# A change to a kernel

A Trainium2 kernel in raw Bass. Each change is traced through the code before it is run; then its result is given, and at the end why.

## The inputs

From the reference program:

~~~python
D_MODEL = 1024
BATCH = 1
SEQ = 256
DEPTH = 2
HEAD_DIM = 64
CHUNK = 64
FOX_HEADS = 4
FOX_BLOCK = 128
GLA_HEADS = 4
GLA_LOWRANK = 16
GLA_TAU = 16.0
RET_HEADS = 4
ROPE_THETA = 10000.0
SSD_HEADS = 8
SSD_GROUPS = 2
SSD_STATE = 64
SSD_CONV = 4
SSD_INNER = SSD_HEADS * HEAD_DIM
SSD_CONV_CH = SSD_INNER + 2 * SSD_GROUPS * SSD_STATE
FOX_W = FOX_HEADS * HEAD_DIM
GLA_W = GLA_HEADS * HEAD_DIM
RET_W = RET_HEADS * HEAD_DIM
N_BRANCH = 4
FFN_HIDDEN = ((8 * D_MODEL + 3 * 256 - 1) // (3 * 256)) * 256
NORM_EPS = 1e-6
IN_SPLITS = (FOX_W, FOX_W, FOX_W, FOX_HEADS,
             GLA_W, GLA_W, GLA_W, GLA_LOWRANK, GLA_W,
             RET_W, RET_W, RET_W, RET_W,
             SSD_INNER, SSD_CONV_CH, SSD_HEADS,
             N_BRANCH * D_MODEL)
N_IN = sum(IN_SPLITS)
GRID_W = 64
CTX_LEN = 256
N_MIXERS = 4
N_MOD = 9
D_FF = 2816
EPS = 1e-6
ROPE_BASE = 10000.0
ROPE_DIM = 64
Q_BLOCK = 128
NEG_INF = -1e30
MLA_HEADS = 8
MLA_Q_RANK = 512
MLA_KV_RANK = 256
NA_KH = 8
def setup_inputs(seed=0):
    out = dict(first_inputs(seed))
    for name, value in second_inputs(seed + 1).items():
        if name != "x":
            out[name + "_2"] = value
    return out
def setup_inputs(seed=0):
    import zlib
    import numpy as np
    out = dict(_drawn_inputs(seed))
    spreads = {}
    factors = {'ln2': 3.012,
     'fox_qn': 8.0,
     'fox_kn': 8.0,
     'gla_b': 2.96,
     'gla_norm': 5.442,
     'ret_norm': 6.031,
     'ssd_conv_b': 6.034,
     'ssd_norm': 3.913,
     'ctx_2': 3.469,
     'mod_b_2': 4.761,
     'norm_g_2': 8.0,
     'final_norm_g_2': 2.799,
     'mla_q_norm_2': 8.0,
     'mla_kv_norm_2': 8.0,
     'mla_w_uq_2': 3.53,
     'swa_sink_2': 8.0}
    for name, (base, spread) in spreads.items():
        noise = np.random.default_rng([zlib.crc32(name.encode()), seed]).standard_normal(out[name].shape)
        drawn = base * np.exp(spread * noise) if base else spread * noise
        out[name] = jnp.asarray(drawn.astype(out[name].dtype))
    for name, factor in factors.items():
        out[name] = (out[name] * factor).astype(out[name].dtype)
    return out
~~~

## The kernel

This version passes the check below. Parts that the changes do not touch are left out, as marked.

~~~python
from contextlib import ExitStack, contextmanager
import numpy as np
import concourse.bass as bass
from concourse import mybir
F32 = mybir.dt.float32
F32R = mybir.dt.float32r
I32 = mybir.dt.int32
ALU = mybir.AluOpType
ACT = mybir.ActivationFunctionType
AX_X = mybir.AxisListType.X
P = 128
D = 1024
KT = D // P
SEQ = 256
TT = SEQ // P
CTX = 256
BOTH = SEQ + CTX
DEPTH = 2
# ... lines 19 to 23 left out
FF = 2816
FT = FF // P
# ... lines 26 to 28 left out
MOD_T = N_MOD * KT
# ... lines 30 to 32 left out
MLA_SCALE = float((128 + 64) ** -0.5)
SWA_SCALE = 0.125
# ... lines 35 to 38 left out
FF_PARTS = ((0, 8), (8, 15), (15, FT))
# ... lines 40 to 45 left out
OPEN = {"proj": 3, "ffi": 3, "down": 3, "qkv": 3, "gate": 0, "wo": 1, "mlao": 1, "swao": 1}
# ... lines 47 to 115 left out
    for tag, lots_, is_split in order:
# ... lines 117 to 124 left out
LOTS, RAW, SPLIT = stage_table()
# ... lines 126 to 132 left out
    def made(self, sem, key, inc=1):
        self.count[sem] = self.count.get(sem, 0) + inc
        assert (sem, key) not in self.event, (sem, key)
# ... lines 136 to 138 left out
def build(nc, old, x_in, ctx_in, pos_in, const_in, const1_in, par_in, w_proj, w_gate, w_up, w_out, ffn_in1, ffn_out1,
          mod_w, c_in, ffn_in2, ffn_out2, w_down, w_uq, w_ukv, w_mla_o, w_qkv, w_swa_o, out):
    plan = Plan(old)
    with ExitStack() as ctx:
# ... lines 143 to 147 left out
        def mark(name, key, inc=1):
            plan.made(name, key, inc)
            return sem(name), inc
        def done(name, key):
            if old is not None and (name, key) in old.alias:
                name, key = "free", old.alias[name, key]
            if name == "free":
                name = f"bank{bank_index.get(key, 0)}_free"
            return sem(name), plan.value(name, key)
# ... lines 157 to 163 left out
        def bank_free(key):
            b = ring["n"] % RING
            ring["n"] += 1
            plan.banks[key] = b
            name = f"bank{b}_free"
            before = plan.count.get(name, 0)
            plan.made(name, key)
            return sem(name), before
        def bank_of(key):
            return psum[:, bank_index.get(key, 0), :]
        def freed(key, name=None, event=None):
            assert key not in plan.taken, key
            plan.taken.add(key)
            if name:
                plan.alias[name, event] = key
            return sem(f"bank{bank_index.get(key, 0)}_free"), 1
# ... lines 180 to 186 left out
        psum = ctx.enter_context(nc.psum_tensor("psum", [P, 8, 512], F32))[:, :, :]
# ... lines 188 to 190 left out
        X = sb("X", [P, KT, BOTH])
        h_at = place["at"]
        HHI = sb("HHI", [P, KT, BOTH], F32R)
        b1_at = place["at"]
        HLO = sb("HLO", [P, KT, BOTH], F32R)
# ... lines 196 to 206 left out
        R = sb("R", [P, BOTH])
        const = sb("const", [P, N_CONST])
        par = sb("par", [P, N_PAR])
        MODS = sb("MODS", [P, DEPTH, MOD_T, 2])
        NAS = sb("NAS", [P, DEPTH, 3 * KT, 2])
# ... lines 212 to 230 left out
        def carve(parts, start=0):
            views, at = {}, start
            for name, *shape in parts:
                size = int(np.prod(shape))
                v = arena[:, at:at + size]
                if len(shape) == 2:
                    v = v.rearrange("p (a b) -> p a b", a=shape[0])
                elif len(shape) == 3:
                    v = v.rearrange("p (a b c) -> p a b c", a=shape[0], b=shape[1])
                views[name] = v
                at += size
            assert at <= ARENA, at
            views["end"] = at
            return views
# ... lines 245 to 257 left out
        d1 = carve([("XDT", TT, 512), ("CZ", 2, SEQ), ("CB", 2, CAUSAL),
                    ("L", SSD_HEADS, CAUSAL), ("OD", 4, SEQ), ("OQ", 4, SEQ)], m1["end"])
        d2 = carve([("DX", 1, SEQ), ("DA", 1, SEQ), ("DL", 1, SEQ), ("CS", 1, SEQ), ("NCS", 1, SEQ), ("AE", 1, 1)],
                   small["end"])
# ... lines 262 to 267 stand in the diff
        T1, SQ1 = (carve([("b", KT, SEQ)], at)["b"] for at in (m1["end"], m1["end"] + 6144))
        T2, SQA = (carve([("b", KT, BOTH)], at)["b"] for at in (0, KT * BOTH))
        mg = carve([("tmp", 4, 512)], m1["end"] + 8192)["tmp"]
        def first(tag):
            return tag[0] in ("n1", "n2")
        def h_of(tag):
# ... lines 274 to 279 stand in the diff
                    ("VM", 4, 1024), ("CQ", 6, BOTH), ("PTX", 4, SEQ), ("PTC", 2, SEQ), ("NM", 1, 8), ("RS", 1, 8), ("RC", 1, 8)])
        n = MLA_H * BOTH + 4 * BOTH + 4 * SEQ
        b2.update({k: v for k, v in carve([("SQ2", 6, BOTH)], n).items() if k != "end"})
        n += MLA_H * BOTH + BOTH + 5 * SEQ
        b2.update({k: v for k, v in carve([("RM", 2, BOTH)], n).items() if k != "end"})
# ... lines 285 to 311 left out
        def lo_ready(tag, k):
            return sem("weights_lo"), SPLIT_AT[tag, k] + 1
        def lot_done(tag, k):
            return done("filled", ("lot", tag, k))
        def lot_event(ins, tag, k):
            ins.then_inc(*mark("filled", ("lot", tag, k)))
# ... lines 318 to 324 left out
        def split_blocks(tag, j, k, c):
            s = split_slot(tag, j)
            return tuple(w[:, s, 0:k * c].rearrange("p (k c) -> p k c", k=k) for w in (whi, wlo))
# ... lines 328 to 340 left out
        def _(sp):
# ... lines 342 to 348 left out
            def ffo(tag, w):
                stream(sp, tag, lambda j: w[j // 3][:, FF_PARTS[j % 3][0] * P:FF_PARTS[j % 3][1] * P],
                       lambda j: (FF_PARTS[j % 3][1] - FF_PARTS[j % 3][0]) * P)
            for l in range(DEPTH):
                stream(sp, f"proj{l}", tiles(w_proj[l]))
                if l == 0:
                    sp.dma_start(const1[:, :], const1_in).then_inc(*mark("const1_loaded", 0, 16))
                    sp.dma_start(CROW.rearrange("p s k -> p (s k)"), c_in.to_broadcast([P, 2 * D])).then_inc(*mark("c_loaded", 0, 16))
# ... lines 357 to 359 left out
                if l == DEPTH - 1:
                    sp.wait_ge(*done("merged_t", (l, KT - 1)))
                    sp.dma_start(X[:, :, SEQ:BOTH], ctx_in).then_inc(*mark("ctx_loaded", 0, 16))
# ... lines 363 to 368 left out
                    stream(sp, "down", tiles(w_down))
                    stream(sp, "uq", tiles(w_uq))
                    stream(sp, "ukv", tiles(w_ukv))
                    stream(sp, "mlao", tiles(w_mla_o))
                else:
                    stream(sp, "qkv", tiles(w_qkv))
# ... lines 375 to 377 left out
            sp.wait_ge(*done("normed", ("final", KT - 1)))
# ... lines 379 to 384 left out
        def _(pe):
            ident, ones, heads64 = cst("ident"), cst("ones"), cst("heads64")
            mm = pe.matmul
            def head_row(heads, h, n):
                return cst("ident", heads)[:, h:h + 1].to_broadcast([heads, n])
            def norm_sum(tag, n):
# ... lines 391 to 396 stand in the diff
                return mm(out_, w[1], a[0], start=False, stop=stop)
            def open_wide(tag, keys, widths, h, ready):
                for j, key in enumerate(keys):
                    pe.wait_ge(*lo_ready(tag, j))
                    pe.wait_ge(*bank_free(key))
                for c in range(KT):
                    pe.wait_ge(*ready(c))
                    for j, (key, n) in enumerate(zip(keys, widths)):
                        w = split_blocks(tag, j, KT, P)
                        last = mm3(bank_of(key)[:, 0:n], (w[0][:, c, :], w[1][:, c, :]), (h[0][:, c, 0:n], h[1][:, c, 0:n]),
# ... lines 407 to 412 stand in the diff
                return last
            def dense_lot(tag, k, n, h):
                pe.wait_ge(*lo_ready(tag, k))
                w = split_blocks(tag, k, KT, P)
                pe.wait_ge(*bank_free((tag, k)))
                lot_event(tile3(bank_of((tag, k)), w, h, n), tag, k)
            def dense(tag, n, h, ready):
                first = OPEN[tag.rstrip("0123456789")]
# ... lines 421 to 430 stand in the diff
                        pe.wait_ge(*done("hidden", (tag, b - 1)))
                    w = split_blocks(tag_out, k, b - a, P)
                    tkey = (tag, "o", k // 3)
                    if k % 3 == 0:
                        pe.wait_ge(*bank_free(tkey))
                    bank = bank_of(tkey)
                    for c in range(a, b):
# ... lines 438 to 443 stand in the diff
                    if part == 0:
                        pe.wait_ge(*bank_free(keys + (tt,)))
                    bank = bank_of(keys + (tt,))
# ... lines 447 to 451 left out
            def project(l):
                tag, h = f"proj{l}", h_of(("n1", l))
                open_wide(tag, [("p", l, name) for name in PROJ_LOTS[:OPEN["proj"]]], [SEQ] * OPEN["proj"], h, lambda c: done("h_ready", (("n1", l), c)))
                for j, name in enumerate(PROJ_LOTS):
# ... lines 456 to 458 left out
                    pe.wait_ge(*lo_ready(tag, j))
                    if "." in name:
                        last = values3(("p", l, name[:2]), tag, j, int(name[3]), TT, h)
                    else:
                        key = ("p", l, name)
                        pe.wait_ge(*bank_free(key))
                        last = tile3(bank_of(key), split_blocks(tag, j, KT, P), h, SEQ)
                    lot_event(last, tag, j)
            def head_sums(key, src, wait, n=512):
                pe.wait_ge(*done(*wait))
                pe.wait_ge(*bank_free(key))
                bank = bank_of(key)
                mm(bank[:, 0:n], heads64, flat(src), start=True, stop=True).then_inc(*mark("filled", key))
            def fox_pe(l, j):
# ... lines 473 to 476 left out
                if FOX_SCORES <= j < FOX_SCORES + HEADS:
# ... lines 478 to 481 left out
                    for qt in range(TT):
                        nk, q = P * (qt + 1), slice(qt * P, qt * P + P)
                        pe.wait_ge(*bank_free(("fs", l, h, qt)))
# ... lines 485 to 605 left out
            def ssd_pe(l):
# ... lines 607 to 625 left out
                for g in range(2):
                    pe.wait_ge(*bank_free(("cb", l, g)))
# ... lines 628 to 632 left out
                for h in range(SSD_HEADS):
                    pe.wait_ge(*bank_free(("sg", l, h)))
# ... lines 635 to 640 left out
                pe.wait_ge(*bank_free(("yss", l)))
# ... lines 642 to 646 left out
            def merge_pe(l):
# ... lines 648 to 651 left out
                for b in range(10 * KT):
# ... lines 653 to 656 left out
                    half = int(c >= 4)
                    key = ("up", l, m, half)
                    if c in (0, 4):
                        pe.wait_ge(*bank_free(key))
# ... lines 661 to 667 left out
                    elif b % 8 == 7:
                        lot_event(last, tag, j)
                dense(f"wo{l}", SEQ, h_of(("n1", l)), lambda c: done("merged", (l, c)))
            def turned(key, event, src):
                pe.wait_ge(*done(*event))
# ... lines 673 to 679 stand in the diff
                    bank = bank_of(("mss", part))
                    for k in range(a, b):
                        last = mm(bank, ones, b2["SQ2"][:, k, :], start=(k == a), stop=(k == b - 1))
# ... lines 683 to 685 left out
                for j in range(6):
                    pe.wait_ge(*loaded("uq", j))
                    w = raw_blocks("uq", j, 8, P)
                    for t in range(2):
                        key = ("uq", 2 * j + t)
                        pe.wait_ge(*bank_free(key))
# ... lines 692 to 696 left out
                for j in range(2):
                    pe.wait_ge(*loaded("ukv", j))
                    w = raw_blocks("ukv", j, 8, P)
                    for t in range(4):
                        key = ("kn", 4 * j + t)
                        pe.wait_ge(*bank_free(key))
# ... lines 703 to 708 left out
                for half in range(2):
                    pe.wait_ge(*loaded("ukv", 2 + half))
                    w = raw_blocks("ukv", 2 + half, 2, 512)
                    for kt in range(4):
                        key = ("mv", kt, half)
                        pe.wait_ge(*bank_free(key))
# ... lines 715 to 722 left out
                def scores(h):
                    p, i = slice(HD * (h % 2), HD * (h % 2) + HD), h // 2
                    KA, KR = b2["KA"][p, 0, :], b2["KR"][p, 0, :]
                    for qt in range(4):
                        pe.wait_ge(*bank_free(("ms", h, qt)))
# ... lines 728 to 740 left out
                def transposes(h):
                    for qt in range(4):
                        nk = 4 if qt < 2 else 2
                        pe.wait_ge(*done("mla_p", (h, qt)))
                        pe.wait_ge(*bank_free(("mt", h, qt)))
# ... lines 746 to 749 left out
                def attend(h):
                    pe.wait_ge(*done("mla_pt", (h, 3)))
                    pe.wait_ge(*bank_free(("mo", h)))
# ... lines 753 to 759 left out
                scores(0)
                for h in range(MLA_H):
                    transposes(h)
# ... lines 763 to 772 stand in the diff
                        last = tile3(bank_of(("sq", j)), split_blocks("qkv", j, KT, P), (HHI, HLO), SEQ)
                    else:
                        last = values3(("sv",), "qkv", j, j - 10, 4, (HHI, HLO))
                    lot_event(last, "qkv", j)
# ... lines 777 to 783 stand in the diff
                pe.wait_ge(*done("swa_kr", 1))
                def scores(t):
                    pe.wait_ge(*done("swa_qx", t))
                    for qt in range(2):
                        q = slice(qt * P, qt * P + P)
                        banks = []
                        for i in range(2):
                            pe.wait_ge(*bank_free(("ws", 2 * t + i, qt)))
# ... lines 792 to 803 left out
                def transposes(t):
                    for h in (2 * t, 2 * t + 1):
                        for qt in range(2):
                            pe.wait_ge(*done("swa_p", (h, qt)))
                            pe.wait_ge(*bank_free(("wt", h, qt)))
# ... lines 809 to 812 left out
                def attend(t):
                    pe.wait_ge(*bank_free(("wo2", t)))
# ... lines 815 to 835 left out
            for l in range(DEPTH):
                norm_sum(("n1", l), SEQ)
                project(l)
                gla_pe(l)
                ret_pe(l)
# ... lines 841 to 855 stand in the diff
            A = act.activation
            one, eps = cst("one"), cst("eps")
            def square(tag, n, t):
                A(sq_of(tag)[:, t, 0:n], X[:, t, 0:n], ACT.Square).then_inc(*mark("squares", (tag, t)))
            def split(tag, k):
                i = SPLIT_AT[tag, k]
                if i >= SLOTS:
                    act.wait_ge(*lot_done(*SPLIT[i - SLOTS]))
                act.wait_ge(*loaded(tag, k))
                A(whi[:, i % SLOTS, :], wring[:, raw_slot(tag, k), :], ACT.Copy).then_inc(sem("weights_hi"), 1)
            def split_ahead(tag, k):
                if ahead(tag, k):
# ... lines 868 to 881 stand in the diff
                out_ = flat(out_)
                A(out_, bank[:, 0:n], ACT.Ln, bias=eps, scale=1.0 / count).then_inc(*freed(bank_key))
                act.wait_ge(*done("free", bank_key))
                A(out_, out_, ACT.Exp, scale=-0.5).then_inc(*mark(name, key))
            def ffn(tag_in, tag_out, tag, n, norm, norm_n):
                hi, _, S_ = hid_of(tag)
                for j in range(FT):
                    k, slot = 2 * j + 1, j % 2
                    act.wait_ge(*lot_done(tag_in, k))
                    A(S_[:, slot, 0:n], bank_of((tag_in, k))[:, 0:n], ACT.Silu).then_inc(*freed((tag_in, k), "silu", (tag, j)))
                    split_ahead(tag_in, k - 1)
                    split_ahead(tag_in, k)
# ... lines 894 to 906 stand in the diff
                    if name in PROJ_ACT:
                        dst, key = PROJ_ACT[name], ("p", l, name)
                        act.wait_ge(*lot_done(tag, j))
# ... lines 910 to 924 left out
            def gate_step(l, before, part=None):
                for k in GATE_LOTS[before] if part is None else [GATE_LOTS[before][part]]:
                    act.wait_ge(*lot_done(f"gate{l}", k))
# ... lines 928 to 930 left out
            def softplus_parts(ax, src, name, key, wait):
# ... lines 932 to 934 left out
                A(ax, ax, ACT.Ln, bias=cst("one", ax.shape[0]), scale=1.0).then_inc(*mark(name, key))
            def fox_act(l, j):
                if j == FOX_SQUARES:
                    act.wait_ge(*done("fox_pj", (l, 3)))
                    A(t1["A0"], PJ[:, FQ:FQ + 4, :], ACT.Square).then_inc(*mark("fox_sq", l))
# ... lines 940 to 1032 left out
            def mla_act():
# ... lines 1034 to 1062 left out
                def exps(h):
                    for qt in range(4):
# ... lines 1065 to 1069 left out
                        ins = A(mla_pr(h, qt), bank[:, 0:nk], ACT.Exp, bias=b2["NM"][:, 0, i:i + 1],
                                scale=MLA_SCALE, accum_out=b2["RS"][:, 0, i:i + 1])
# ... lines 1072 to 1089 left out
            def swa_act():
# ... lines 1091 to 1100 left out
                def exps(t):
                    for h in (2 * t, 2 * t + 1):
                        for qt in range(2):
# ... lines 1104 to 1107 left out
                            A(b3["PR"][:, i, :], bank, ACT.Exp, bias=b3["NM"][:, 0, i:i + 1],
                                        scale=SWA_SCALE, accum_out=b3["RS"][:, 0, i:i + 1]).then_inc(*freed(("ws", h, qt), "swa_e", (h, qt)))
                            A(b3["ES"][:, 0, i:i + 1], prm("sink", 0)[:, h:h + 1], ACT.Exp,
                                   bias=b3["NM"][:, 0, i:i + 1]).then_inc(*mark("swa_es", (h, qt)))
                exps(0)
                exps(1)
                for t in range(8):
# ... lines 1115 to 1126 left out
                    A(HHI[:, t, 0:SEQ], bank[:, 0:SEQ], ACT.Copy).then_inc(*mark("swa_ohi", t))
            def norm_hi(tag, n, l=None, n3=None):
                hi, _, T = h_of(tag)
                for k in range(KT):
                    act.wait_ge(*done("normed", (tag, k)))
                    if l is None:
                        ins = A(hi[:, k, 0:n], T[:, k, 0:n], ACT.Copy)
                    else:
                        for s in range(n // SEQ):
                            w = slice(s * SEQ, s * SEQ + SEQ)
                            ins = A(hi[:, k, w], T[:, k, w], ACT.Identity, bias=MODS[:, l, 3 * n3 * KT + k, s:s + 1], scale=1.0)
                    ins.then_inc(*mark("h_hi", (tag, k)))
# ... lines 1139 to 1149 left out
            for l in range(DEPTH):
# ... lines 1151 to 1161 left out
                residual(f"wo{l}", ("n2", l), SEQ)
                rsqrt(R[:, 0:SEQ], ("ss", ("n2", l)), SEQ, D, "factor", ("n2", l))
                norm_hi(("n2", l), SEQ)
                if l:
                    act.wait_ge(*done("ctx_loaded", 0))
# ... lines 1167 to 1182 stand in the diff
        def _(dve):
            v = dve
            TTN, TS, STT = dve.tensor_tensor, dve.tensor_scalar, dve.scalar_tensor_tensor
            half, half8, quarter = cst("half"), cst("half8"), cst("quarter")
            ln = lambda ins: link(dve, "dve_step", ins)
            def angles():
                v.wait_ge(*done("pos_loaded", 0))
                T = [PJ[:, i, :] for i in range(4)]
# ... lines 1191 to 1204 left out
            def split(tag, k):
                v.wait_ge(*hi_ready(tag, k))
                i = split_slot(tag, k)
                TTN(wlo[:, i, :], wring[:, raw_slot(tag, k), :], whi[:, i, :].bitcast(F32), ALU.subtract).then_inc(sem("weights_lo"), 1)
                if (tag, k) in MOD_BEHIND:
                    mod_lot(*divmod(MOD_BEHIND[tag, k], MOD_T))
            def split_ahead(tag, k):
                if ahead(tag, k):
                    split(*ahead(tag, k))
            def mod_lot(l, t):
# ... lines 1215 to 1233 left out
                for i in both:
# ... lines 1235 to 1237 left out
                    elif c in (2, 8):
                        ins = TS(MODS[:, l, chunk, i], MODS[:, l, chunk, i], 0.5, None, ALU.mult)
                if c % 3 == 1 or c in (2, 8):
                    ln(ins)
            def add_square(tag, n, t):
# ... lines 1243 to 1248 stand in the diff
                    if n3 is None:
                        ins = STT(T[:, k, 0:n], X[:, k, 0:n], col(name, l, k), R[:, 0:n], ALU.mult, ALU.mult)
                    else:
                        for s in range(n // SEQ):
                            w = slice(s * SEQ, s * SEQ + SEQ)
                            ins = STT(T[:, k, w], X[:, k, w], NAS[:, l, n3 * KT + k, s:s + 1], R[:, w], ALU.mult, ALU.mult)
                    ins.then_inc(*mark("normed", (tag, k)))
                def rest(k):
                    v.wait_ge(*done("h_hi", (tag, k)))
                    if n3 is None:
                        ins = TTN(lo[:, k, 0:n], T[:, k, 0:n], hi[:, k, 0:n].bitcast(F32), ALU.subtract)
                    else:
                        for s in range(n // SEQ):
                            w = slice(s * SEQ, s * SEQ + SEQ)
                            ins = STT(lo[:, k, w], T[:, k, w], MODS[:, l, 3 * n3 * KT + k, s:s + 1], hi[:, k, w].bitcast(F32),
                                      ALU.add, ALU.subtract)
                    ins.then_inc(*mark("h_ready", (tag, k)))
                v.wait_ge(*done("factor", tag))
                for k in range(KT + 1):
                    if k < KT:
                        scaled(k)
                    if k >= 1 and tag != "final":
                        rest(k - 1)
            def project(l):
                tag = f"proj{l}"
                for j, name in enumerate(PROJ_LOTS):
                    key = ("p", l, name)
                    if name in PROJ_DVE:
                        dst = PROJ_DVE[name]
                        v.wait_ge(*lot_done(tag, j))
                        v.tensor_copy(PJ[:, dst, :], bank_of(key)[:, 0:SEQ]).then_inc(*freed(key, ("fox_pj", "gla_pj", "ret_pj")[dst // 4], (l, dst % 4)))
                    elif name == "misc":
                        v.wait_ge(*lot_done(tag, j))
                        bank = bank_of(key)
                        TS(small["FX"][0:HEADS, 0, :], bank[0:HEADS, 0:SEQ], col("fox_bf", l, 0, HEADS), None, ALU.add).then_inc(*mark("fox_fx", l))
                        v.tensor_copy(small["GLR"][0:LOWRANK, 0, :], bank[32:32 + LOWRANK, 0:SEQ]).then_inc(*mark("glr", l))
                        TS(d2["DX"][0:SSD_HEADS, 0, :], bank[64:64 + SSD_HEADS, 0:SEQ], col("dt_bias", l, 0, SSD_HEADS), None,
                           ALU.add).then_inc(*freed(key, "ssd_dx", l))
                    elif name[3:] == "1":
                        b = PROJ_V[name[:2]]
                        v.wait_ge(*lot_done(tag, j))
# ... lines 1290 to 1316 left out
                    ln(v.tensor_tensor_scan(CC, cst("ones", HEADS)[:, 0:1].to_broadcast([HEADS, SEQ]), FX, 0.0, ALU.mult, ALU.add))
# ... lines 1318 to 1340 left out
            def gla_dve(l):
# ... lines 1342 to 1386 left out
                S = g1["S"]
# ... lines 1388 to 1439 left out
                ln(v.tensor_tensor_scan(CS, cst("ones", SSD_HEADS)[:, 0:1].to_broadcast([SSD_HEADS, SEQ]), DA, 0.0, ALU.mult, ALU.add))
# ... lines 1441 to 1456 left out
            def ssd_dve(l):
# ... lines 1458 to 1473 left out
                for h in range(SSD_HEADS):
# ... lines 1475 to 1479 left out
                    TTN(d1["L"][:, h, :], d1["L"][:, h, :], d1["CB"][:, h // 4, :], ALU.mult).then_inc(*mark("ssd_w", (l, h)))
                gate_step(l, "yo")
                for t in range(4):
                    v.wait_ge(*done("filled", ("yo", l, t)))
                    bank = bank_of(("yo", l, t))
                    STT(d1["OD"][:, t, :], XC[:, t, :], col("ssd_d", l, t), bank[:, 0:SEQ], ALU.mult, ALU.add).then_inc(*freed(("yo", l, t)))
                    dve.wait_ge(*done("free", ("yo", l, t)))
                    v.wait_ge(*done("silu_gate", (l, 4 + t)))
                    TTN(d1["OD"][:, t, :], d1["OD"][:, t, :], SG[:, 4 + t, :], ALU.mult).then_inc(*mark("ssd_od", (l, t)))
# ... lines 1489 to 1493 left out
            def merge_dve(l):
                gate_step(l, "up")
                for m in range(KT):
# ... lines 1497 to 1507 left out
                    TTN(a[:, 0:SEQ], a[:, 0:SEQ], a[:, SEQ:512], ALU.add).then_inc(*mark("merged_t", (l, m)))
# ... lines 1509 to 1515 left out
                residual(f"wo{l}", ("n2", l))
            def merged_lo(l, m):
                v.wait_ge(*done("merged_hi", (l, m)))
# ... lines 1519 to 1531 stand in the diff
                    return
                for s in range(n // SEQ):
                    w = slice(s * SEQ, s * SEQ + SEQ)
                    ins = STT(X[:, m, w], bank[:, w], MODS[:, l, coef * KT + m, s:s + 1], X[:, m, w], ALU.mult, ALU.add)
                ins.then_inc(*freed(key, "x_ready", event))
            def ffn(tag_in, tag_out, tag, n, norm, norm_n, coef=None, l=0):
                hi, lo, S_ = hid_of(tag)
                for j in range(FT):
                    k, slot, up = 2 * j + 1, j % 2, (tag_in, 2 * j)
                    v.wait_ge(*done("silu", (tag, j)))
                    TTN(S_[:, slot, 0:n], S_[:, slot, 0:n], bank_of(up)[:, 0:n], ALU.mult).then_inc(*freed(up, "hid_t", (tag, j)))
                    split_ahead(tag_in, k - 1)
                    split_ahead(tag_in, k)
# ... lines 1545 to 1560 stand in the diff
                for j in range(4):
                    TS(kz[:, 2 * j:2 * j + 2, :], kr, quarter[:, j:j + 1], None, ALU.mult).then_inc(*mark(name, j))
            def turn(dst, src, key, a, b):
                v.wait_ge(*done("filled", key))
                TTN(a, src, cst("cos2"), ALU.mult)
                TTN(b, bank_of(key)[:, 0:SEQ], cst("sin2"), ALU.mult).then_inc(*freed(key))
                v.wait_ge(*done("free", key))
                return TTN(dst, a, b, ALU.add)
            def mla_dve():
# ... lines 1570 to 1573 left out
                for t in range(6):
                    v.wait_ge(*done("mla_r", t // 4))
                    g = col("q_norm", 0, t) if t < 4 else col("kv_norm", 0, t - 4)
                    STT(b2["CQ"][:, t, :], b2["CQ"][:, t, :], g, b2["RM"][:, t // 4, :], ALU.mult, ALU.mult).then_inc(*mark("mla_c", t))
# ... lines 1578 to 1657 left out
            for l in range(DEPTH):
# ... lines 1659 to 1662 left out
                gla_dve(l)
                ret_dve(l)
                ssd_dve(l)
# ... lines 1666 to 1679 stand in the diff
def constants():
    t, t1 = np.zeros((P, N_CONST), np.float32), np.zeros((P, N_CONST1), np.float32)
    def put(name, v):
# ... lines 1683 to 1711 left out
def kernel(**inputs):
# ... lines 1713 to 1723 left out
    def halved(w):
        return asc(w.reshape(P, 2, SLOT).transpose(1, 0, 2))
# ... lines 1726 to 1792 left out
    ffo = lambda w: asc(w.reshape(FT, P, KT, P).transpose(2, 1, 0, 3)).reshape(KT, P, FT * P)
# ... lines 1794 to 1826 left out
~~~

## The check

Each version is built for the chip and then run in the instruction-level simulator with its race detector on. The run must end, and the outputs must be finite and agree with the reference within bounds. A version can fail by a data race, a semaphore race, a deadlock, NaN or inf, wrong values, a read of memory that it has not written, or a refusal by the build. The simulator fills memory that was never written with NaN and refuses most reads of bytes that still belong to an earlier tile.

## Change 1, to the kernel above

~~~diff
--- before.py
+++ after.py
@@ -262,6 +262,7 @@
         HIDHI = sb("HIDHI", [P, FT, BOTH], F32R, at=arena_at)
         HIDLO = sb("HIDLO", [P, FT, BOTH], F32R, at=arena_at + FT * BOTH)
         S = carve([("S", 2, BOTH)], 2 * FT * BOTH)["S"]
+        NORMED = carve([("S", 4, SEQ)], 2 * FT * BOTH)["S"]
         HIDHI1 = sb("HIDHI1", [P, FT, SEQ], F32R, at=arena_at)
         HIDLO1 = sb("HIDLO1", [P, FT, SEQ], F32R, at=arena_at + FT * SEQ)
         S1 = carve([("S", 2, SEQ)], 2 * FT * SEQ)["S"]
@@ -274,6 +275,12 @@
             return (HHI1, HLO1, T1) if first(tag) else (HHI, HLO, T2)
         def sq_of(tag):
             return SQ1 if first(tag) else SQA if tag[0] == "b2" else SQ
+        def halved(tag):
+            return tag[0] in ("b0", "b1") or tag == ("b2", 0)
+        def seqs(s_):
+            return slice(s_ * SEQ, s_ * SEQ + SEQ)
+        def halves_of(tag):
+            return (1, 0) if tag == ("b0", 0) else (0, 1)
         def hid_of(tag):
             return (HIDHI1, HIDLO1, S1) if first(tag) else (HIDHI, HIDLO, S)
         b2 = carve([("QN", MLA_H, BOTH), ("QR", 4, BOTH), ("QX", 4, SEQ), ("KN", MLA_H, BOTH), ("KA", 1, BOTH), ("KR", 1, SEQ), ("TMP", 4, SEQ),
@@ -391,6 +398,10 @@
                 pe.wait_ge(*bank_free(("ss", tag)))
                 pe.wait_ge(*done("sq_sum", (tag, KT - 1)))
                 mm(bank_of(("ss", tag))[:, 0:n], ones, R[:, 0:n], start=True, stop=True).then_inc(*mark("filled", ("ss", tag)))
+            def half_sum(tag, s_):
+                pe.wait_ge(*bank_free(("ss", tag, s_)))
+                pe.wait_ge(*done("sq_sum", (tag, s_, KT - 1)))
+                mm(bank_of(("ss", tag, s_))[:, 0:SEQ], ones, R[:, seqs(s_)], start=True, stop=True).then_inc(*mark("filled", ("ss", tag, s_)))
             def mm3(out_, w, a, start, stop):
                 mm(out_, w[0], a[0], start=start, stop=False)
                 mm(out_, w[0], a[1], start=False, stop=False)
@@ -407,6 +418,22 @@
                                    c == 0, c == KT - 1)
                         if c == KT - 1:
                             lot_event(last, tag, j)
+            def open_halves(tag, keys, norm):
+                one_, two = halves_of(norm)
+                for j, key in enumerate(keys):
+                    pe.wait_ge(*lo_ready(tag, j))
+                    pe.wait_ge(*bank_free(key))
+                for s_ in (one_, two):
+                    for c in range(KT):
+                        pe.wait_ge(*done("h_ready", (norm, s_, c)))
+                        for j, key in enumerate(keys):
+                            w = split_blocks(tag, j, KT, P)
+                            last = mm3(bank_of(key)[:, seqs(s_)], (w[0][:, c, :], w[1][:, c, :]),
+                                       (HHI[:, c, seqs(s_)], HLO[:, c, seqs(s_)]), c == 0, c == KT - 1)
+                            if s_ == two and c == KT - 1:
+                                lot_event(last, tag, j)
+                        if s_ == one_ and c == 2:
+                            half_sum(norm, two)
             def tile3(bank, w, h, n):
                 for c in range(KT):
                     last = mm3(bank[:, 0:n], (w[0][:, c, :], w[1][:, c, :]), (h[0][:, c, 0:n], h[1][:, c, 0:n]), c == 0, c == KT - 1)
@@ -421,10 +448,19 @@
                 open_wide(tag, [(tag, k) for k in range(first)], [n] * first, h, ready)
                 for k in range(first, LOTS[tag]):
                     dense_lot(tag, k, n, h)
-            def ffn(tag_in, tag_out, tag, n):
-                dense(tag_in, n, h_of(tag), lambda c: done("h_ready", (tag, c)))
+            def dense_behind(tag, norm):
+                first = 3 if norm == ("b0", 0) else 2
+                open_halves(tag, [(tag, k) for k in range(first)], norm)
+                for k in range(first, LOTS[tag]):
+                    dense_lot(tag, k, BOTH, (HHI, HLO))
+            def ffn(tag_in, tag_out, tag, n, norm):
+                if halved(tag):
+                    dense_behind(tag_in, tag)
+                else:
+                    dense(tag_in, n, h_of(tag), lambda c: done("h_ready", (tag, c)))
                 hi, lo, _ = hid_of(tag)
-                for k in range(LOTS[tag_out]):
+                tail = 3 if n == BOTH and halved(norm) else 0
+                for k in range(LOTS[tag_out] - tail):
                     pe.wait_ge(*lo_ready(tag_out, k))
                     a, b = FF_PARTS[k % 3]
                     if k < 3:
@@ -438,6 +474,27 @@
                         last = mm3(bank[:, 0:n], (w[0][:, c - a, :], w[1][:, c - a, :]), (hi[:, c, 0:n], lo[:, c, 0:n]),
                                    c == 0, c == FT - 1)
                     lot_event(last, tag_out, k)
+                    if norm == ("b0", 0) and k == 12:
+                        half_sum(norm, 1)
+                if not tail:
+                    return
+                for s_ in range(2):
+                    tkey = (tag, "o", KT - 1, s_)
+                    pe.wait_ge(*bank_free(tkey))
+                    for k in range(LOTS[tag_out] - tail, LOTS[tag_out]):
+                        if s_ == 0:
+                            pe.wait_ge(*lo_ready(tag_out, k))
+                        a, b = FF_PARTS[k % 3]
+                        w = split_blocks(tag_out, k, b - a, P)
+                        for c in range(a, b):
+                            last = mm3(bank_of(tkey)[:, 0:SEQ], (w[0][:, c - a, :], w[1][:, c - a, :]),
+                                       (hi[:, c, seqs(s_)], lo[:, c, seqs(s_)]), c == 0, c == FT - 1)
+                        if s_:
+                            lot_event(last, tag_out, k)
+                            if k % 3 == 0:
+                                half_sum(norm, 0)
+                        elif k % 3 == 2:
+                            last.then_inc(*mark("filled", ("half", tag_out, KT - 1)))
             def values3(keys, tag, j, part, tiles_, h):
                 w = split_blocks(tag, j, KT // 2, 256)
                 for tt in range(tiles_):
@@ -673,7 +730,7 @@
                 pe.wait_ge(*bank_free(key))
                 mm(bank_of(key)[:, 0:SEQ], cst("turn"), src, start=True, stop=True).then_inc(*mark("filled", key))
             def mla_pe():
-                dense("down", BOTH, (HHI, HLO), lambda c: done("h_ready", (("b1", 0), c)))
+                dense_behind("down", ("b1", 0))
                 pe.wait_ge(*done("mla_sq", 5))
                 for part, (a, b) in enumerate(((0, 4), (4, 6))):
                     pe.wait_ge(*bank_free(("mss", part)))
@@ -763,10 +820,27 @@
                     if h + 1 < MLA_H:
                         scores(h + 1)
                     attend(h)
-                dense("mlao", BOTH, (HHI, HLO), lambda c: done("mla_o", c))
+                open_wide("mlao", [("mlao", 0)], [BOTH], (HHI, HLO), lambda c: done("mla_o", c))
+                for k in range(1, 5):
+                    dense_lot("mlao", k, BOTH, (HHI, HLO))
+                for s_ in range(2):
+                    for k in range(5, KT):
+                        if s_ == 0:
+                            pe.wait_ge(*lo_ready("mlao", k))
+                        pe.wait_ge(*bank_free(("mlao", k, s_)))
+                        w = split_blocks("mlao", k, KT, P)
+                        for c in range(KT):
+                            last = mm3(bank_of(("mlao", k, s_))[:, 0:SEQ], (w[0][:, c, :], w[1][:, c, :]),
+                                       (HHI[:, c, seqs(s_)], HLO[:, c, seqs(s_)]), c == 0, c == KT - 1)
+                        if s_ == 0:
+                            last.then_inc(*mark("filled", ("half", "mlao", k)))
+                        else:
+                            lot_event(last, "mlao", k)
+                            if k == 5:
+                                half_sum(("b2", 0), 0)
             def swa_pe():
-                open_wide("qkv", [("sq", j) for j in range(OPEN["qkv"])], [BOTH, BOTH, SEQ], (HHI, HLO), lambda c: done("h_ready", (("b1", 1), c)))
-                for j in range(OPEN["qkv"], 12):
+                open_halves("qkv", [("sq", j) for j in range(2)], ("b1", 1))
+                for j in range(2, 12):
                     pe.wait_ge(*lo_ready("qkv", j))
                     if j < 10:
                         pe.wait_ge(*bank_free(("sq", j)))
@@ -777,7 +851,7 @@
                     if j == 3:
                         for i in range(2):
                             turned(("tk", i), ("swa_kab", i), b3["KAB"][:, i, 0:SEQ])
-                    elif j < 10:
+                    elif 4 <= j < 10:
                         turned(("tq", j - 4), ("swa_qs", j - 4), b3["QS"][:, j - 4, :])
                 for t in (6, 7):
                     turned(("tq", t), ("swa_qs", t), b3["QS"][:, t, :])
@@ -841,15 +915,14 @@
                 ssd_pe(l)
                 merge_pe(l)
                 norm_sum(("n2", l), SEQ)
-                ffn(f"ffi{l}", f"ffo{l}", ("n2", l), SEQ)
+                ffn(f"ffi{l}", f"ffo{l}", ("n2", l), SEQ, ("b0", 0) if l else ("n1", 1))
             for l in range(DEPTH):
-                norm_sum(("b0", l), BOTH)
-                ffn(f"ffi2{l}0", f"ffo2{l}0", ("b0", l), BOTH)
-                norm_sum(("b1", l), BOTH)
+                ffn(f"ffi2{l}0", f"ffo2{l}0", ("b0", l), BOTH, ("b1", l))
                 (mla_pe, swa_pe)[l]()
                 n = BOTH if l == 0 else SEQ
-                norm_sum(("b2", l), n)
-                ffn(f"ffi2{l}1", f"ffo2{l}1", ("b2", l), n)
+                if l:
+                    norm_sum(("b2", l), n)
+                ffn(f"ffi2{l}1", f"ffo2{l}1", ("b2", l), n, "final" if l else ("b0", 1))
             norm_sum("final", SEQ)
         @block.scalar
         def _(act):
@@ -868,14 +941,46 @@
                     split(*ahead(tag, k))
             def logarithm_table():
                 A(SPARE[:, 0:1], one, ACT.Ln)
+            def square_half(tag, s_, t):
+                A(sq_of(tag)[:, t, seqs(s_)], X[:, t, seqs(s_)], ACT.Square).then_inc(*mark("squares", (tag, s_, t)))
+            def half_factor(tag, s_):
+                rsqrt(R[:, seqs(s_)], ("ss", tag, s_), SEQ, D, "factor", (tag, s_))
+            def half_hi(tag, s_, tiles_, l, n3):
+                for k in tiles_:
+                    act.wait_ge(*done("normed", (tag, s_, k)))
+                    A(HHI[:, k, seqs(s_)], NORMED[:, k % 4, :], ACT.Identity, bias=MODS[:, l, 3 * n3 * KT + k, s_:s_ + 1],
+                      scale=1.0).then_inc(*mark("h_hi", (tag, s_, k)))
+            def half_tail(tag, lots_, tiles_, norm):
+                n3, l = int(norm[0][1]), norm[1]
+                for t in tiles_:
+                    act.wait_ge(*done("half_ready", (tag, t)))
+                    square_half(norm, 0, t)
+                split_ahead(tag, lots_[0])
+                half_factor(norm, 0)
+                half_hi(norm, 0, range(2), l, n3)
+                for t in tiles_[:-1]:
+                    act.wait_ge(*done("x_ready", (tag, t)))
+                    square_half(norm, 1, t)
+                half_hi(norm, 0, range(2, 3), l, n3)
+                act.wait_ge(*done("x_ready", (tag, tiles_[-1])))
+                square_half(norm, 1, tiles_[-1])
+                half_hi(norm, 0, range(3, KT), l, n3)
+                half_factor(norm, 1)
+                half_hi(norm, 1, range(KT), l, n3)
+                for k in lots_[1:]:
+                    split_ahead(tag, k)
             def residual(tag, norm, n):
                 logarithm_table()
-                for k in range(KT):
+                tail = 3 if halved(norm) else 0
+                for k in range(KT - tail):
                     if k < KT - 1:
                         split_ahead(tag, k)
                     act.wait_ge(*done("x_ready", (tag, k)))
                     square(norm, n, k)
-                split_ahead(tag, KT - 1)
+                if tail:
+                    half_tail(tag, range(5, 8), range(5, 8), norm)
+                else:
+                    split_ahead(tag, KT - 1)
             def rsqrt(out_, bank_key, n, count, name, key):
                 act.wait_ge(*done("filled", bank_key))
                 bank = bank_of(bank_key)
@@ -894,13 +999,31 @@
                     act.wait_ge(*done("hid_t", (tag, j)))
                     A(hi[:, j, 0:n], S_[:, slot, 0:n], ACT.Copy).then_inc(*mark("hid_hi", (tag, j)))
                 logarithm_table()
-                for k in range(3 * KT):
+                tail = 3 if n == BOTH and halved(norm) else 0
+                for k in range(3 * KT - tail):
                     if k < 3 * KT - 1:
                         split_ahead(tag_out, k)
                     if k % 3 == 2:
-                        act.wait_ge(*done("x_ready", (tag_out, k // 3)))
-                        square(norm, norm_n, k // 3)
+                        m = k // 3
+                        act.wait_ge(*done("x_ready", (tag_out, m)))
+                        if norm == ("b0", 0):
+                            square_half(norm, 0, m)
+                            if m < 4:
+                                square_half(norm, 1, 2 * m)
+                                square_half(norm, 1, 2 * m + 1)
+                            else:
+                                if m == 4:
+                                    half_factor(norm, 1)
+                                half_hi(norm, 1, range(2 * m - 8, 2 * m - 6), 0, 0)
+                        else:
+                            square(norm, norm_n, m)
+                if tail:
+                    half_tail(tag_out, range(21, 24), range(7, 8), norm)
+                    return
                 split_ahead(tag_out, 3 * KT - 1)
+                if norm == ("b0", 0):
+                    half_factor(norm, 0)
+                    half_hi(norm, 0, range(KT), 0, 0)
             def project(l):
                 tag = f"proj{l}"
                 for j, name in enumerate(PROJ_LOTS):
@@ -1167,16 +1290,13 @@
                     act.wait_ge(*done("h_ready", (("n2", l), KT - 1)))
                 ffn(f"ffi{l}", f"ffo{l}", ("n2", l), SEQ, *((("b0", 0), BOTH) if l else (("n1", 1), SEQ)))
             for l in range(DEPTH):
-                rsqrt(R[:, 0:BOTH], ("ss", ("b0", l)), BOTH, D, "factor", ("b0", l))
-                norm_hi(("b0", l), BOTH, l, 0)
                 ffn(f"ffi2{l}0", f"ffo2{l}0", ("b0", l), BOTH, ("b1", l), BOTH)
-                rsqrt(R[:, 0:BOTH], ("ss", ("b1", l)), BOTH, D, "factor", ("b1", l))
-                norm_hi(("b1", l), BOTH, l, 1)
                 (mla_act, swa_act)[l]()
                 n = BOTH if l == 0 else SEQ
                 residual(("mlao", "swao")[l], ("b2", l), n)
-                rsqrt(R[:, 0:n], ("ss", ("b2", l)), n, D, "factor", ("b2", l))
-                norm_hi(("b2", l), n, l, 2)
+                if l:
+                    rsqrt(R[:, 0:n], ("ss", ("b2", l)), n, D, "factor", ("b2", l))
+                    norm_hi(("b2", l), n, l, 2)
                 ffn(f"ffi2{l}1", f"ffo2{l}1", ("b2", l), n, *((("b0", 1), BOTH) if l == 0 else ("final", SEQ)))
             rsqrt(R[:, 0:SEQ], ("ss", "final"), SEQ, D, "factor", "final")
         @block.vector
@@ -1243,6 +1363,62 @@
                 v.wait_ge(*done("squares", (tag, t)))
                 TTN(R[:, 0:n], R[:, 0:n], sq_of(tag)[:, t, 0:n], ALU.add).then_inc(*mark("sq_sum", (tag, t)))
                 v.wait_ge(*done("sq_sum", (tag, t)))
+            def add_square_half(tag, s_, t):
+                v.wait_ge(*done("squares", (tag, s_, t)))
+                r = R[:, seqs(s_)]
+                TTN(r, r, sq_of(tag)[:, t, seqs(s_)], ALU.add).then_inc(*mark("sq_sum", (tag, s_, t)))
+                v.wait_ge(*done("sq_sum", (tag, s_, t)))
+            def half_scaled(tag, s_, k, l, n3):
+                STT(NORMED[:, k % 4, :], X[:, k, seqs(s_)], NAS[:, l, n3 * KT + k, s_:s_ + 1], R[:, seqs(s_)], ALU.mult,
+                    ALU.mult).then_inc(*mark("normed", (tag, s_, k)))
+            def half_rest(tag, s_, k, l, n3):
+                v.wait_ge(*done("h_hi", (tag, s_, k)))
+                STT(HLO[:, k, seqs(s_)], NORMED[:, k % 4, :], MODS[:, l, 3 * n3 * KT + k, s_:s_ + 1],
+                    HHI[:, k, seqs(s_)].bitcast(F32), ALU.add, ALU.subtract).then_inc(*mark("h_ready", (tag, s_, k)))
+            def half_norm(tag, s_, l, n3):
+                v.wait_ge(*done("factor", (tag, s_)))
+                for k in range(KT + 1):
+                    if k < KT:
+                        half_scaled(tag, s_, k, l, n3)
+                    if k:
+                        half_rest(tag, s_, k - 1, l, n3)
+            def add_half(m, bank, s_, coef, l):
+                return STT(X[:, m, seqs(s_)], bank[:, 0:SEQ], MODS[:, l, coef * KT + m, s_:s_ + 1], X[:, m, seqs(s_)],
+                           ALU.mult, ALU.add)
+            def half_tail(tag, lots_, keys, norm, coef, l_in):
+                n3, l = int(norm[0][1]), norm[1]
+                tiles_ = range(KT - len(keys), KT)
+                def second(m, key):
+                    v.wait_ge(*lot_done(tag, lots_[m - tiles_[-1] - 1]))
+                    add_half(m, bank_of(key + (1,)), 1, coef, l_in).then_inc(*freed(key + (1,), "x_ready", (tag, m)))
+                for m, key in zip(tiles_, keys):
+                    v.wait_ge(*done("filled", ("half", tag, m)))
+                    add_half(m, bank_of(key + (0,)), 0, coef, l_in).then_inc(*freed(key + (0,), "half_ready", (tag, m)))
+                    add_square_half(norm, 0, m)
+                split_ahead(tag, lots_[0])
+                v.wait_ge(*done("factor", (norm, 0)))
+                s, r = (lambda k: half_scaled(norm, 0, k, l, n3)), (lambda k: half_rest(norm, 0, k, l, n3))
+                s(0)
+                s(1)
+                r(0)
+                s(2)
+                r(1)
+                for m, key in zip(tiles_[:-1], keys):
+                    second(m, key)
+                s(3)
+                r(2)
+                second(tiles_[-1], keys[-1])
+                s(4)
+                r(3)
+                for m in tiles_:
+                    add_square_half(norm, 1, m)
+                for k in range(5, KT):
+                    s(k)
+                    r(k - 1)
+                r(KT - 1)
+                half_norm(norm, 1, l, n3)
+                for k in lots_[1:]:
+                    split_ahead(tag, k)
             def norm(tag, n, name, l, n3=None):
                 hi, lo, T = h_of(tag)
                 def scaled(k):
@@ -1519,13 +1695,17 @@
                 TTN(HLO1[:, m, :], mg[:, 2 * (m % 2), 0:SEQ], HHI1[:, m, :].bitcast(F32), ALU.subtract).then_inc(*mark("merged", (l, m)))
             def residual(tag, norm, coef=None, n=SEQ, l=0):
                 ln(v.memset(R[:, 0:n], 0.0))
-                for k in range(KT):
+                tail = 3 if halved(norm) else 0
+                for k in range(KT - tail):
                     v.wait_ge(*lot_done(tag, k))
                     add_tile(k, bank_of((tag, k)), (tag, k), coef, n, (tag, k), l)
                     if k < KT - 1:
                         split_ahead(tag, k)
                     add_square(norm, n, k)
-                split_ahead(tag, KT - 1)
+                if tail:
+                    half_tail(tag, range(5, 8), [(tag, k) for k in range(5, 8)], norm, coef, l)
+                else:
+                    split_ahead(tag, KT - 1)
             def add_tile(m, bank, key, coef, n, event, l=0):
                 if coef is None:
                     TTN(X[:, m, 0:n], X[:, m, 0:n], bank[:, 0:n], ALU.add).then_inc(*freed(key, "x_ready", event))
@@ -1545,16 +1725,36 @@
                     v.wait_ge(*done("hid_hi", (tag, j)))
                     TTN(lo[:, j, 0:n], S_[:, slot, 0:n], hi[:, j, 0:n].bitcast(F32), ALU.subtract).then_inc(*mark("hidden", (tag, j)))
                 ln(v.memset(R[:, 0:norm_n], 0.0))
-                for k in range(3 * KT):
+                if norm == ("b0", 0):
+                    v.wait_ge(*done("ctx_loaded", 0))
+                tail = 3 if n == BOTH and halved(norm) else 0
+                for k in range(3 * KT - tail):
                     m, bkey = k // 3, (tag, "o", k // 3)
                     if k % 3 == 2:
                         v.wait_ge(*lot_done(tag_out, k))
                         add_tile(m, bank_of(bkey), bkey, coef, n, (tag_out, m), l)
                     if k < 3 * KT - 1:
                         split_ahead(tag_out, k)
-                    if k % 3 == 2:
+                    if k % 3 == 2 and norm == ("b0", 0):
+                        add_square_half(norm, 0, m)
+                        if m < 4:
+                            add_square_half(norm, 1, 2 * m)
+                            add_square_half(norm, 1, 2 * m + 1)
+                        else:
+                            if m == 4:
+                                v.wait_ge(*done("factor", (norm, 1)))
+                            for i in (2 * m - 8, 2 * m - 7):
+                                half_scaled(norm, 1, i, 0, 0)
+                            for i in (2 * m - 8, 2 * m - 7):
+                                half_rest(norm, 1, i, 0, 0)
+                    elif k % 3 == 2:
                         add_square(norm, norm_n, m)
+                if tail:
+                    half_tail(tag_out, range(21, 24), [(tag, "o", KT - 1)], norm, coef, l)
+                    return
                 split_ahead(tag_out, 3 * KT - 1)
+                if norm == ("b0", 0):
+                    half_norm(norm, 0, 0, 0)
             def rope_keys(src, kr, kz, tmp, name):
                 ln(rope(kr[:, :, 0:SEQ], src[:, :, 0:SEQ], cst("cos2"), cst("sin2"), tmp[:, 0:2, 0:SEQ], tmp[:, 2:4, 0:SEQ]))
                 ln(v.tensor_copy(kr[:, :, SEQ:BOTH], src[:, :, SEQ:BOTH]))
@@ -1666,14 +1866,12 @@
                 merge_dve(l)
                 norm(("n2", l), SEQ, "ln2", l)
                 ffn(f"ffi{l}", f"ffo{l}", ("n2", l), SEQ, *((("b0", 0), BOTH) if l else (("n1", 1), SEQ)))
-            v.wait_ge(*done("ctx_loaded", 0))
             for l in range(DEPTH):
-                norm(("b0", l), BOTH, None, l, 0)
                 ffn(f"ffi2{l}0", f"ffo2{l}0", ("b0", l), BOTH, ("b1", l), BOTH, 2, l)
-                norm(("b1", l), BOTH, None, l, 1)
                 (mla_dve, swa_dve)[l]()
                 n = BOTH if l == 0 else SEQ
-                norm(("b2", l), n, None, l, 2)
+                if l:
+                    norm(("b2", l), n, None, l, 2)
                 ffn(f"ffi2{l}1", f"ffo2{l}1", ("b2", l), n, *((("b0", 1), BOTH) if l == 0 else ("final", SEQ)), 8, l)
             norm("final", SEQ, "final_g", 0)
     return plan
~~~

### Trace

1. Hunks in order.
- `NORMED`: a [P,4,SEQ] view at arena offset 2·22·512 = 22528, the same 1024 elements as `S`.
- Helpers `halved`, `seqs`, `halves_of`.
- PE: `half_sum` (bank `("ss",tag,s_)`), `open_halves`, `dense_behind`, an `ffn` tail with banks `(tag,"o",7,s_)`, `mlao` lots 5 to 7 in halves, `qkv` opened with 2 lots, `elif 4 <= j < 10`, and `norm_sum` removed for b0, b1 and (b2,0).
- ACT: `square_half`, `half_factor`, `half_hi`, `half_tail`; whole-width `rsqrt` and `norm_hi` removed.
- DVE: `add_square_half`, `half_scaled`, `half_rest`, `half_norm`, `add_half`, `half_tail`; the `ctx_loaded` wait moves into `ffn`; whole-width `norm` removed.

2. PSUM accumulation. `open_halves` starts the second half with `c == 0` in the bank of the first half. The Trainium skill, "PSUM — Partial Sum Buffer", states that a first matmul clears the bank's written-bits but not its data, and that matmuls complete in program order. The first half ends at `c == KT - 1` before the second begins, so its sum stays intact. `half_sum` at `c == 2` writes its own bank.

3. Event keys. `half_sum` runs once per half: (b0,0) half 1 at `k == 12` and half 0 in `open_halves` (`two` = 0). For tail norms, half 0 runs at k = 21 (or `mlao` k = 5) and half 1 in `open_halves`. `("half",tag_out,7)` is marked at s_=0, k=23, and DVE waits on it with m=7. In `second`, `lots_[m - tiles_[-1] - 1]` gives `lots_[-1]` = 23 for m=7, and `lots_[-3]` = 5 for `mlao` m=5. The lines match. For tag (b2,1), n = SEQ, so `tail` = 0.

4. Slot reuse in `NORMED` (k % 4). DVE order is s0 s1 r0 s2 r1 s3 r2 s4. `half_rest(0)` waits for `h_hi` 0 before s4 rewrites slot 0, which orders the ACT read. DVE's own r0 read and s4 write are separated by waits on `h_hi` 1 and 2 only. The same holds for `S` against `NORMED`: the last `ffn` read of `S` precedes the later `lot_done` waits, which follow PE's wait on `hidden` 21. That overlap is closed.

5. Does `NORMED` overlap MLA buffers? In `b2`, QN ends at 4096, QR at 6144, QX at 7168, KN at 11264, KA at 11776, KR at 12032, TMP at 13056, VM at 17152, CQ at 20224, PTX at 21248 and PTC at 21760, with MLA_H = 8. The end is 21784, below 22528. `SQA` spans 4096 to 8192. The extent of `b3` is left out.

6. Deadlock in the ffn tail, for `ffo200` with norm (b1,0). PE fills half 0, then lot 21 of half 1, then `half_sum(norm,0)` waits for `sq_sum` (0,7). DVE adds half 0 and ACT squares it, so the sum arrives. Both engines call `split_ahead(tag,21)`, and ACT's split waits at most on lot 21, which is already issued. ACT runs `half_hi` 0 to 2 and then waits for `x_ready` 7; DVE issues s0, s1, r0, s2, r1, s3, r2, `second(7)`. Each wait is met by an earlier step of the other engine. The splits for lots 22 and 23 are deferred until after `half_norm(norm,1)`. `open_halves` needs 2 next lots before half 0. The first tail needs lots 21 to 23 resident while only one more split is issued, so two next lots need `ahead` to reach far enough. `SLOTS` and `ahead` are left out. With split-ahead distance d, split(21+d) is the last one issued, and two lots past 23 require 21+d ≥ 25, so d = 4. For (b0,0), all splits up to 23+d are issued, and `first` = 3 needs only d ≥ 3. The passing `OPEN` of 3 shows d ≥ 3, not d ≥ 4. If d = 3, only lot 24 is split. PE then waits `lo_ready(tag,1)` before it reaches `half_sum(norm,two)`, ACT waits in `half_factor(norm,1)` for that sum, and the split it needs comes after: a cycle. If d = 4, split(21+4) reuses a slot whose lot is at most 21 only when `SLOTS` ≥ 4. The choice of 3 for (b0,0) and 2 for tails fits d = 4: 23+4 allows up to 4 lots, and 21+4 allows exactly 2. The printed lines do not decide d.

7. Bank ring. In the `mlao` tail the order is (5,0), (6,0), (7,0), (5,1), ss0, (6,1), (7,1), then `ffi` 0, `ffi` 1, ss1. `RING` is left out. The halves 0 are freed before `factor` 0. (5,1) and (6,1) are freed after r1, and (7,1) after r2. None of these depends on PE passing `open_halves`. The two open lots plus ss1 need three banks, as the passing `OPEN` of 3 did.

8. Writes of HHI/HLO half 0 while PE still runs. In the `mlao` tail, PE reads `HHI[:, c, seqs(1)]` for lots 6 and 7 while ACT writes `HHI[:, k, seqs(0)]`. These bytes are disjoint, and half 0 reads ended at `("half","mlao",7)`, which precedes `half_ready`. Half 1 writes follow `factor` 1 and therefore PE's `half_sum`, issued after lot 7. For (b0,0), `half_hi(norm,1)` starts at m = 4 while PE reads `HIDHI1`/`HIDLO1` in the arena below 11264; HHI is outside it, and `ffi1` used `HHI1`, finished by then. The placement of `SQ` and `HHI1` is left out; `square` wrote the same `SQ` columns at this stage before.

9. `R`. DVE clears `R[:, 0:512]` at `memset`. For (b0,0), half 1 tiles 0 to 7 are added at m = 0 to 3. PE's `half_sum` at k = 12 waits for `sq_sum` (1,7), which comes after lot 11. ACT's `half_factor` overwrites `R` half 1 after `filled`, while DVE adds only into half 0. In tail norms, `add_square` covers the full width for early tiles before the halves. `X` half 1 is read by ACT after `act.wait_ge(*done("ctx_loaded", 0))`, and by DVE after the moved wait.

10. `X` and ACT's squares. `half_scaled` only reads `X`. `add_half` half 1 writes `X[:,7,256:512]`, and `square_half` reads it after `x_ready`. s(7) reads `X` half 0 on DVE after the `sq_sum` wait that follows `half_ready`.

11. `qkv` lot 2 moves to the loop. `tile3(..., SEQ)` is printed for one branch, and the `4 <= j` guard stops an index of −2. Lots 0 and 1 fill both halves, as the earlier widths [BOTH, BOTH] did. `h_ready` for all halves is passed before j = 2.

12. `filled` order. It is incremented only by PE matmuls, which finish in order. `factor`, `h_hi` and `squares` come from ACT alone, and `normed`, `h_ready` and `sq_sum` from DVE alone. `half_ready` and `x_ready` alias bank semaphores, each freed once.

13. Weighing. No printed line yields a certain fault. The open risks are the split distance of step 6 (a hang if it is 3) and the same-engine slot reuse of step 4. In step 4, r0 is complete before s4 only through later waits; in `half_norm`, s4 follows r2's wait on `h_hi` 2, which does not follow r0. That is a DVE read followed by a DVE write on one in-order queue. The riskiest new access is the `NORMED` rewrite, closed against ACT by `v.wait_ge(*done("h_hi", (tag, s_, k)))`. The forecast is a pass.

Verdict before the run: it passes the check (chance of passing: 66 in 100).

### Result

The version passed the check. It also gave the right result on a Trainium2 chip.

## Why change 1 passed

A near version failed with a data race:

~~~text
PsumBankConflict: PSUM bank conflict (core 0): DVE READ(psum) and the earlier PE WRITE(psum) both use PSUM bank 5, partitions 0-31, and nothing orders them: the earlier instruction is PE instruction #8861 and engine DVE is only synchronized with PE instructions through #8842.
Prior Instruction I-11471 :  PE Matmult out=[dt.float32@psum_set+2816:[[4096, 128], [1, 256]]] in=[dt.float32r@HIDHI_72_set+3328:[[11264, 128], [1, 256]], dt.float32r@whi_50_set+3840:[[4096, 128], [1, 128]]] start_tensor_calc=False stop_tensor_calc=False tile_size=(128, 128) tile_position=(0, 0) 
[cut]
~~~

From that version to this one:

~~~diff
--- before.py
+++ after.py
@@ -479,15 +479,14 @@
                 if not tail:
                     return
-                tkey = (tag, "o", KT - 1)
                 for s_ in range(2):
+                    tkey = (tag, "o", KT - 1, s_)
+                    pe.wait_ge(*bank_free(tkey))
                     for k in range(LOTS[tag_out] - tail, LOTS[tag_out]):
                         if s_ == 0:
                             pe.wait_ge(*lo_ready(tag_out, k))
-                            if k % 3 == 0:
-                                pe.wait_ge(*bank_free(tkey))
                         a, b = FF_PARTS[k % 3]
                         w = split_blocks(tag_out, k, b - a, P)
                         for c in range(a, b):
-                            last = mm3(bank_of(tkey)[:, seqs(s_)], (w[0][:, c - a, :], w[1][:, c - a, :]),
+                            last = mm3(bank_of(tkey)[:, 0:SEQ], (w[0][:, c - a, :], w[1][:, c - a, :]),
                                        (hi[:, c, seqs(s_)], lo[:, c, seqs(s_)]), c == 0, c == FT - 1)
                         if s_:
@@ -829,8 +828,8 @@
                         if s_ == 0:
                             pe.wait_ge(*lo_ready("mlao", k))
-                            pe.wait_ge(*bank_free(("mlao", k)))
+                        pe.wait_ge(*bank_free(("mlao", k, s_)))
                         w = split_blocks("mlao", k, KT, P)
                         for c in range(KT):
-                            last = mm3(bank_of(("mlao", k))[:, seqs(s_)], (w[0][:, c, :], w[1][:, c, :]),
+                            last = mm3(bank_of(("mlao", k, s_))[:, 0:SEQ], (w[0][:, c, :], w[1][:, c, :]),
                                        (HHI[:, c, seqs(s_)], HLO[:, c, seqs(s_)]), c == 0, c == KT - 1)
                         if s_ == 0:
@@ -1385,5 +1384,5 @@
                         half_rest(tag, s_, k - 1, l, n3)
             def add_half(m, bank, s_, coef, l):
-                return STT(X[:, m, seqs(s_)], bank[:, seqs(s_)], MODS[:, l, coef * KT + m, s_:s_ + 1], X[:, m, seqs(s_)],
+                return STT(X[:, m, seqs(s_)], bank[:, 0:SEQ], MODS[:, l, coef * KT + m, s_:s_ + 1], X[:, m, seqs(s_)],
                            ALU.mult, ALU.add)
             def half_tail(tag, lots_, keys, norm, coef, l_in):
@@ -1392,8 +1391,8 @@
                 def second(m, key):
                     v.wait_ge(*lot_done(tag, lots_[m - tiles_[-1] - 1]))
-                    add_half(m, bank_of(key), 1, coef, l_in).then_inc(*freed(key, "x_ready", (tag, m)))
+                    add_half(m, bank_of(key + (1,)), 1, coef, l_in).then_inc(*freed(key + (1,), "x_ready", (tag, m)))
                 for m, key in zip(tiles_, keys):
                     v.wait_ge(*done("filled", ("half", tag, m)))
-                    add_half(m, bank_of(key), 0, coef, l_in).then_inc(*mark("half_ready", (tag, m)))
+                    add_half(m, bank_of(key + (0,)), 0, coef, l_in).then_inc(*freed(key + (0,), "half_ready", (tag, m)))
                     add_square_half(norm, 0, m)
                 split_ahead(tag, lots_[0])
~~~

The riskiest place is the half-width tail, in `ffn` and in `mlao`: DVE reads the finished half 0 out of PSUM while PE still accumulates half 1. The Trainium skill, "PSUM — Partial Sum Buffer", gives the rule: two engines on one bank and quadrant collide even at different columns, so the guard goes by bank. Here each half has its own key and bank: `tkey = (tag, "o", KT - 1, s_)` with `pe.wait_ge(*bank_free(tkey))`, and `bank_free(("mlao", k, s_))`. DVE reads `bank_of(key + (0,))` after `("half", tag, m)` and `bank_of(key + (1,))` after `lot_done`.

The near version kept both halves in one bank, `bank_of(tkey)[:, seqs(s_)]`. Its message names a PE write at `psum_set+2816` = 5·512 + 256, bank 5, columns 256 to 511, which is half 1, fed from `HIDHI` at 3328 = 6·512 + 256, chunk 6 of half 1. That is the `ffn` tail. The DVE read is cut from the message; in the diff the reader of that bank at this point is `add_half(m, bank_of(key), 0, coef, l_in)`, whose wait covers PE only to the end of half 0 (#8842, not #8861). The count agrees: `mm3` issues three matmuls a chunk, so the first matmul of chunk 6 in half 1 is 6·3 + 1 = 19 after the end of half 0, and 8861 − 8842 = 19.

`open_halves` does share a bank between halves, but `lot_event` fires only at `s_ == two and c == KT - 1`, so no reader starts earlier.

The trace in hindsight. No single step decided it. Steps 1 and 7 list the per-half banks, but none tests a DVE read of half 0 against PE's writes of half 1; step 13 named the `NORMED` rewrite as riskiest instead. Step 5 is right: NM, RS and RC end at 21784, and `SQ2` (7168 to 10240) and `RM` (13056 to 14080) stay below; it rested on the left-out extent of `b3`. Step 13 is false in saying that `h_hi` 2 "does not follow r0": `half_hi` waits for `normed` 2, which s2 signals, and DVE issues s2 after r0. Step 4's "only" holds for `half_norm`; in `half_tail` the `lot_done` waits of `second` also lie between r0 and s4. Steps 6, 7 and 8 rested on left-out `ahead`, `SLOTS`, `RING` and `SQ`; step 6 inferred distance 4 from the chosen constants. The result settles the hang doubt and the r0/s4 slot reuse for this check.

To carry over. When a matmul output is split into column halves so that another engine can read the first half early, check that each half has its own PSUM bank, that the reader's wait covers the last matmul into the shared bank, or that PE waits for that read before it writes the second half.
